# A change to a kernel

A Trainium2 kernel in raw Bass. Each change is traced through the code before it is run; then its result is given, and at the end why.

## The inputs

From the reference program:

~~~python
D_MODEL = 1024
BATCH = 1
SEQ = 256
DEPTH = 1
DEC_BATCH = 1
DEC_SEQ = 1024
PAST_LEN = 128
A_HEADS = 8
A_HEAD_DIM = 64
A_WIDTH = A_HEADS * A_HEAD_DIM
A_CONV = 5
A_CHUNK = 64
B_GROUPS = ((128, 1), (512, 4), (2048, 16))
B_HEADS_PER_GROUP = 4
B_HEADS = B_HEADS_PER_GROUP * len(B_GROUPS)
B_HEAD_DIM = 64
B_WIDTH = B_HEADS * B_HEAD_DIM
B_OUT_WIDTH = B_HEADS_PER_GROUP * B_HEAD_DIM
B_BLOCK = 64
N_EXPERTS = 16
D_EXPERT = 1024
CAPACITY_FACTOR = 2
EPS = 1e-6
NEG = -1e30
SPLIT_POINTS = (3 * A_WIDTH,
                4 * A_WIDTH,
                4 * A_WIDTH + 2 * A_HEADS,
                4 * A_WIDTH + 4 * A_HEADS,
                4 * A_WIDTH + 4 * A_HEADS + 3 * B_WIDTH)
IN_WIDTH = 4 * A_WIDTH + 4 * A_HEADS + 3 * B_WIDTH + 2 * D_MODEL
kernel_name = "hybrid_deltanet_dilated_attn_ec_moe_encoder"
_drawn_inputs = setup_inputs
def setup_inputs(seed: int = 0) -> dict:
    key = jax.random.key(seed)
    ks = jax.random.split(key, 20)
    f32 = jnp.float32
    nrm = lambda k, shape, scale: jax.random.normal(k, shape, f32) * scale
    dt0 = jnp.exp(jax.random.uniform(ks[6], (DEPTH, 2, A_HEADS), f32, math.log(1e-3), math.log(1e-1)))
    return {
        "x_prompt": nrm(ks[0], (BATCH, SEQ, D_MODEL), 1.0),
        "x_sample": nrm(ks[1], (DEC_BATCH, DEC_SEQ, D_MODEL), 1.0),
        "norm_mix": 1.0 + nrm(ks[2], (DEPTH, D_MODEL), 0.02),
        "w_in": nrm(ks[3], (DEPTH, D_MODEL, IN_WIDTH), D_MODEL ** -0.5),
        "conv_w": nrm(ks[4], (DEPTH, A_CONV, 3 * A_WIDTH), A_CONV ** -0.5),
        "a_log": jnp.log(jax.random.uniform(ks[5], (DEPTH, 2, A_HEADS), f32, 1.0, 16.0)),
        "dt_bias": dt0 + jnp.log(-jnp.expm1(-dt0)),
        "a_norm": 1.0 + nrm(ks[7], (DEPTH, A_HEAD_DIM), 0.02),
        "w_proj_a": nrm(ks[8], (DEPTH, A_WIDTH, D_MODEL), A_WIDTH ** -0.5),
        "w_proj_b": nrm(ks[9], (DEPTH, B_OUT_WIDTH, D_MODEL), B_OUT_WIDTH ** -0.5),
        "w_out": nrm(ks[10], (DEPTH, D_MODEL, D_MODEL), D_MODEL ** -0.5),
        "norm_ffn": 1.0 + nrm(ks[11], (DEPTH, D_MODEL), 0.02),
        "w_router": nrm(ks[12], (DEPTH, D_MODEL, N_EXPERTS), D_MODEL ** -0.5),
        "w_gate": nrm(ks[13], (DEPTH, N_EXPERTS, D_MODEL, D_EXPERT), D_MODEL ** -0.5),
        "w_up": nrm(ks[14], (DEPTH, N_EXPERTS, D_MODEL, D_EXPERT), D_MODEL ** -0.5),
        "w_down": nrm(ks[15], (DEPTH, N_EXPERTS, D_EXPERT, D_MODEL), D_EXPERT ** -0.5),
        "norm_final": 1.0 + nrm(ks[16], (D_MODEL,), 0.02),
    }
def setup_inputs(seed=0):
    import zlib
    import numpy as np
    out = dict(_drawn_inputs(seed))
    spreads = {}
    factors = {'norm_mix': 2.969, 'a_norm': 4.656, 'norm_ffn': 3.375, 'norm_final': 2.861}
    for name, (base, spread) in spreads.items():
        noise = np.random.default_rng([zlib.crc32(name.encode()), seed]).standard_normal(out[name].shape)
        drawn = base * np.exp(spread * noise) if base else spread * noise
        out[name] = __import__('jax').numpy.asarray(drawn.astype(out[name].dtype))
    for name, factor in factors.items():
        out[name] = (out[name] * factor).astype(out[name].dtype)
    return out
~~~

## The kernel

This version passes the check below. Parts that the changes do not touch are left out, as marked.

~~~python
from contextlib import ExitStack, contextmanager
from dataclasses import dataclass
import numpy as np
import concourse.bass as bass
from concourse import mybir
ALU = mybir.AluOpType
ACT = mybir.ActivationFunctionType
F32 = mybir.dt.float32
U32 = mybir.dt.uint32
AX = mybir.AxisListType
P = 128
D = 1024
KT = D // P
TS, TP = 1024, 256
T = TS + TP
NT = T // P
# ... lines 17 to 26 left out
    held = []
# ... lines 28 to 51 left out
        mm = pe.matmul(out, stationary[a], moving[b], start=(first and n == 0), stop=(last and n == len(pairs) - 1))
# ... lines 53 to 62 left out
    sb = lambda n, d: ctx.enter_context(nc.sbuf_tensor(n, [P, 2, KT, P], d))
    sem = nc.alloc_semaphore
# ... lines 65 to 67 left out
        sb = lambda n, s, d=F32: ctx.enter_context(nc.sbuf_tensor(n, s, d))
        ps = lambda n, s: ctx.enter_context(nc.psum_tensor(n, s, F32))
        sem = ctx.enter_context(signals(nc))
# ... lines 71 to 182 left out
        sb = lambda n, s, d=F32: ctx.enter_context(nc.sbuf_tensor(n, s, d))
        ps = lambda n, s: ctx.enter_context(nc.psum_tensor(n, s, F32))
        sem = ctx.enter_context(signals(nc))
# ... lines 186 to 197 left out
        eps = sb("ch_eps", [P, 1])
# ... lines 199 to 442 left out
    low = n if ORDER[n] >= TS // P else n + 1
# ... lines 444 to 448 left out
def keep_busy(pe, bank, ident, count):
    for _ in range(count):
        pe.matmul(bank, ident[:], ident[:], start=True, stop=True)
def phase_attention(nc, io, dr, ident, spare, begun):
    with ExitStack() as ctx:
        sb = lambda n, s, d=F32: ctx.enter_context(nc.sbuf_tensor(n, s, d))
        ps = lambda n, s: ctx.enter_context(nc.psum_tensor(n, s, F32))
        sem = ctx.enter_context(signals(nc))
# ... lines 457 to 460 left out
        bias = sb("at_bias", [P, BIASES, GH, WIN])
# ... lines 462 to 627 left out
                def exponentials(u):
                    t, g = u // 3, u % 3
                    b = t % LOADED_AHEAD
                    act.wait_ge(max_done, u + 1)
                    if u >= 2:
                        act.wait_ge(exp_done, u - 1)
                    act.activation(negmax[:, u % 2, :], stage[:, b, g, GH * HD:GH * HD + GH], ACT.Copy, scale=-1.0).then_inc(neg_done, 1)
                    act.wait_ge(neg_done, u + 1)
                    if u >= 3:
                        act.wait_ge(turned_done, u - 2)
                    for slot, h in enumerate(UNIT_HEADS):
                        e = act.activation(p[:, u % 3, slot, :], s[:, u % 2, slot, :], ACT.Exp, bias=negmax[:, u % 2, h:h + 1],
                                           accum_out=stage[:, b, g, GH * HD + GH + h:GH * HD + GH + h + 1])
                    e.then_inc(exp_done, 1)
# ... lines 642 to 712 left out
def phase_tokens(nc, io, dr, nT, nT_lo, ident, wbuf, w_ready):
    with ExitStack() as ctx:
        sb = lambda n, s, d=F32: ctx.enter_context(nc.sbuf_tensor(n, s, d))
        ps = lambda n, s: ctx.enter_context(nc.psum_tensor(n, s, F32))
        sem = ctx.enter_context(signals(nc))
# ... lines 718 to 722 left out
        bias = sb("dc_bias", [P, 2, HEADS])
# ... lines 724 to 733 left out
        rows = sb("sc_rows", [P, 2, 2 * NH, CH])
        cols = sb("sc_cols", [P, 2, 5, NH])
# ... lines 736 to 1105 left out
        for d, k, rows in parts:
# ... lines 1107 to 1129 left out
        for form, src in ((0, xt), (1, x)):
# ... lines 1131 to 1138 left out
RING = 4
# ... lines 1140 to 1147 left out
LOADED_EARLY = 2
LOADS = 7
LT, AT, QT, KD = range(4)
DELTA_SHAPES = dict(la=[P, 4, NH, CH], blk=[P, 2, NH, BLK], kv=[P, 2, NH, HD], cols=[P, 5, NH])
# ... lines 1152 to 1157 left out
        half = slice(HD * d, HD * d + HD)
# ... lines 1159 to 1171 left out
        for dst, name in zip(self.masks, ("mask16", "mask32", "spread", "eye64")):
# ... lines 1173 to 1179 left out
    sb = lambda n, shape: ctx.enter_context(nc.sbuf_tensor(n, shape, F32))
# ... lines 1181 to 1183 left out
def phase_delta(nc, io, dr, ident, begun, load_ahead):
    with ExitStack() as ctx:
        sb = lambda n, s, d=F32: ctx.enter_context(nc.sbuf_tensor(n, s, d))
        ps = lambda n, s: ctx.enter_context(nc.psum_tensor(n, s, F32))
        sem = ctx.enter_context(signals(nc))
# ... lines 1189 to 1191 left out
        cols = [*begun.cols, *(sb(f"dl_cols{r}", DELTA_SHAPES["cols"]) for r in range(LOADED_EARLY, RING))]
# ... lines 1193 to 1437 left out
EXPERTS = 16
CAP_S, CAP_P = 2 * TS // EXPERTS, 2 * TP // EXPERTS
SLOTS = CAP_S + CAP_P
HALF = 512
MIXER_WEIGHTS = 4
def shared_weights(nc, ctx, io):
    held = ctx.enter_context(nc.sbuf_tensor("weights", [P, HELD, KT, PIECE], F32))
    wide = [held[:, n:n + 2].rearrange("p s k c -> p (s k c)").rearrange("p (k c) -> p k c", c=D) for n in range(0, HELD, 2)]
    mixer = wide[0], wide[1][:, 0:2], wide[2:]
    mixer_ready = nc.alloc_semaphore("mixer_weights_ready")
    w_loaded = [nc.alloc_semaphore(f"expert_weights_{n}_loaded") for n in range(HELD)]
    def load_mixer(engine):
        rows = lambda w: w.rearrange("(k p) c -> p k c", p=P)
# ... lines 1451 to 1465 stand in the diff
        sem = ctx.enter_context(signals(nc))
        wa, wb, wo = weights
# ... lines 1468 to 1470 left out
        eps = sb("mg_eps", [P, 1])
# ... lines 1472 to 1478 left out
        st = sb("mg_st", [P, 2, 128])
# ... lines 1480 to 1484 left out
        mix_t = sb("mg_mix_t", [P, KT, P])
        x2 = sb("mg_x2", [P, 2, D])
        sqx = sb("mg_sqx", [P, D])
# ... lines 1488 to 1517 stand in the diff
            @block.sync
            def _(sp):
# ... lines 1520 to 1535 left out
                for c in range(NT + LAST):
                    if has(c + 1):
                        load(c + 1)
                    if has(c - 4):
# ... lines 1540 to 1544 left out
                        sp.dma_start(dr["hn"][r, :], hn[:, t % 2]).then_inc(hn_stored[t % 2], 16)
                    if has(c - 1):
                        t = c - 1
# ... lines 1548 to 1569 stand in the diff
                    pool.wait_ge(inputs[b], 64 * (t // 2 + 1))
# ... lines 1571 to 1577 left out
                    pool.tensor_tensor(heads, heads, bc_head(st[:, b, 0:HEADS]), ALU.mult).then_inc(S["on1"], 1)
                    pool.wait_ge(S["on1"], t + 1)
                    pool.tensor_tensor(heads, heads, again[:].unsqueeze(1).to_broadcast([P, HEADS, HD]), ALU.mult).then_inc(S["on2"], 1)
# ... lines 1581 to 1586 stand in the diff
                pe.wait_ge(weights_ready, 16 * MIXER_WEIGHTS)
# ... lines 1588 to 1622 left out
                def turn_in(t):
                    pe.wait_ge(S["on_done"], t + 1)
                    pe.wait_ge(S["ob_done"], t + 1)
                    if t >= 1:
# ... lines 1627 to 1632 stand in the diff
                        mm = pe.transpose(in_turned[:, 4 + k, :], ob[:, t % 2, k * P:(k + 1) * P], ident[:])
                    mm.then_inc(S["on_turned"], 1)
                def logits(t):
                    pe.wait_ge(S["hn_t"], t + 1)
                    if t >= 1:
                        pe.wait_ge(S["lexp"], t)
                    pe.wait_ge(S["on_t"], min(t + 4, NT))
# ... lines 1640 to 1645 stand in the diff
                    if has(c - 3):
# ... lines 1647 to 1678 stand in the diff
                        if t >= 1:
                            act.wait_ge(S["sqx"], t)
                        act.activation(sqx[:], x2[:, b], ACT.Square, accum_out=st[:, b, 64:65]).then_inc(S["sqx"], 1)
                        act.wait_ge(S["sqx"], t + 1)
# ... lines 1683 to 1695 stand in the diff
# ... lines 1696 to 1701 left out
                        act.activation(st[:, b, 0:8], st[:, b, 8:16], ACT.Exp, scale=-0.5).then_inc(S["rstd_on"], 1)
                        act.wait_ge(S["dm"], c + 1)
                        act.activation(st[:, b, 16:28], st[:, b, 16:28], ACT.Exp).then_inc(S["eatt"], 1)
# ... lines 1705 to 1710 stand in the diff
                        if t >= 2:
                            act.wait_ge(S["y_done"], 4 * (t - 1))
                        act.copy(mixin_t[:, t % 2], in_turned[:, 0:6, :]).then_inc(S["on_t"], 1)
            @block.vector
            def _(dve):
                dve.wait_ge(S["const"], 48)
                dve.wait_ge(S["eps"], 2)
                def one(name, at, ins):
                    ins.then_inc(S[name], 1)
                    dve.wait_ge(S[name], at)
# ... lines 1721 to 1729 left out
                    dve.tensor_tensor(gb_part[:], y[:, 1, :], gates[:, t % 3, D + h * 512:D + h * 512 + 512], ALU.mult).then_inc(S["gb"], 1)
                    dve.wait_ge(S["ga"], n)
                    dve.wait_ge(S["gb"], n)
                    one("mixed", n, dve.tensor_tensor(mix[:, b, cols], mix[:, b, cols], gb_part[:], ALU.add))
# ... lines 1734 to 1762 left out
                def residual(t, h):
                    b, cols = t % 2, slice(h * 512, h * 512 + 512)
                    if h == 0:
                        dve.wait_ge(x_loaded[b], 16 * (t // 2 + 1))
                        if t >= 2:
                            dve.wait_ge(S["hn"], t - 1)
                            dve.wait_ge(x2_stored[b], 16 * (t // 2))
                    dve.wait_ge(S["out_done"], 2 * t + h + 1)
                    dve.tensor_tensor(x2[:, b, cols], out[:, h, :], xin[:, b, cols], ALU.add).then_inc(S["x2"], 1)
                def normed(t):
                    b = t % 2
                    dve.wait_ge(S["rstd_x"], t + 1)
                    if t >= 2:
                        dve.wait_ge(S["hn_turned"], t - 1)
                        dve.wait_ge(hn_stored[b], 16 * (t // 2))
                    dve.scalar_tensor_tensor(out=hn[:, b], in0=x2[:, b], scalar=st[:, b, 66:67], in1=fgain[:], op0=ALU.mult, op1=ALU.mult).then_inc(S["hn"], 1)
                def highest(t):
                    o = t % 2
                    dve.wait_ge(S["logits"], t + 1)
                    one("lmax", t + 1, dve.tensor_reduce(st[:, o, 68:69], logit, AX.X, ALU.max))
                    dve.tensor_scalar(st[:, o, 69:70], st[:, o, 68:69], -1.0, None, ALU.mult).then_inc(S["lneg"], 1)
                def affinities(t):
                    o = t % 2
# ... lines 1786 to 1810 stand in the diff
                        normed(c - 4)
                    if has(c - 5):
                        affinities(c - 5)
                    if has(c - 2):
# ... lines 1815 to 1857 stand in the diff
HELD = 8
SPLIT = 5
# ... lines 1860 to 1879 stand in the diff
        ub = sb("ex_ub", [P, 2, SLOTS])
        yb = sb("ex_yb", [P, 2, SLOTS])
# ... lines 1882 to 1894 left out
        g_acc = ps("ex_g_acc", [P, 2, 512])
# ... lines 1896 to 1899 left out
# ... lines 1900 to 1908 stand in the diff
        xp_turned, xpt_hi, xpt_lo = sem("ex_xp_turned"), sem("ex_xpt_hi"), sem("ex_xpt_lo")
# ... lines 1910 to 1921 left out
        H = NT // FINAL_SLOTS
        LAST_ROWS = ((CAP_S, ys, gain_s), (CAP_P, yp, gain_p))
        def opens(e):
            return e % GANG == GANG - 1 and e + 1 < EXPERTS
# ... lines 1926 to 1942 stand in the diff
                sp.wait_ge(xp_turned, 2 * GANGS)
# ... lines 1944 to 1952 left out
# ... lines 1953 to 1969 stand in the diff
                    if e >= 1:
                        pool.wait_ge(scattered, 32 * e)
# ... lines 1972 to 1979 stand in the diff
                    if e % GANG == 1 and e // GANG + 1 < GANGS:
                        gather_prompt(e // GANG + 1)
# ... lines 1982 to 1992 left out
            def _(pe):
# ... lines 1994 to 2046 left out
                def turn_back(e, n):
# ... lines 2048 to 2056 left out
                            pe.wait_ge(xt_lo, 2 * (e + 2))
                    for k in range(KT):
                        mm = pe.transpose(turned[0:slots.stop - slots.start, k // 4, (k % 4) * P:(k % 4 + 1) * P], yt[:, k, slots], ident[:])
                    mm.then_inc(y_turned, 1)
                turn_in_prompt(0)
                pe.wait_ge(xpt_lo, 2)
                turn_in(0)
                for e in range(EXPERTS):
# ... lines 2065 to 2087 left out
            def _(act):
                def round_weights(i):
                    if i >= NP * EXPERTS:
                        return
                    act.wait_ge(w_loaded[i % HELD], 16 * (i // HELD + 1))
                    if i >= SPLIT:
                        act.wait_ge(used, i - SPLIT + 1)
                    act.copy(w_hi[:, i % SPLIT], held[:, i % HELD]).then_inc(w_rounded, 1)
# ... lines 2096 to 2135 left out
                def round_h(e, j):
                    act.wait_ge(h_done, 4 * e + j + 1)
# ... lines 2138 to 2145 stand in the diff
                    act.activation(dst[:, 0:HALF], turned[0:rows, 0, :], ACT.Copy, scale=gain[:, e:e + 1]).then_inc(ys_act, 1)
                def final_square(t):
# ... lines 2148 to 2152 left out
                    act.activation(squares, xall[:, t, :], ACT.Square, accum_out=ss[:, 0, t:t + 1]).then_inc(fn_sumsq, 1)
# ... lines 2154 to 2164 stand in the diff
                            down_half(e - 1, 3)
# ... lines 2166 to 2205 left out
            def _(dve):
                def split_weights(i):
                    if i >= NP * EXPERTS:
                        return
                    dve.wait_ge(w_rounded, i + 1)
                    rest(dve, w_lo[:, i % SPLIT], held[:, i % HELD], w_hi[:, i % SPLIT]).then_inc(w_split, 1)
# ... lines 2212 to 2240 left out
                def y_columns(e, j):
                    dve.wait_ge(yb_out, 4 * e + j + 1)
                    if j == 0 and e >= 1:
                        dve.wait_ge(y_turned, 2 * e)
# ... lines 2245 to 2252 stand in the diff
                    dve.tensor_scalar(dst[:, HALF:], turned[0:rows, 1, :], gain[:, e:e + 1], None, ALU.mult).then_inc(ys_dve, 1)
                def final_inverse(h):
                    cols = slice(H * h, H * h + H)
# ... lines 2256 to 2264 left out
                def add_rows(n):
# ... lines 2266 to 2268 left out
                    for half in range(2):
                        cols = slice(HALF * half, HALF * half + HALF)
                        last = dve.scalar_tensor_tensor(out=buf[:, cols], in0=turned[0:rows, half, :], scalar=gain[:, LAST_E:], in1=buf[:, cols], op0=ALU.mult, op1=ALU.add)
                    last.then_inc(rows_added, 1)
                def scale_rows(n):
# ... lines 2274 to 2276 left out
                    dve.tensor_scalar(here(1), here(0), 1.0 / D, EPS, ALU.mult, ALU.add).then_inc(rows_mean, 1)
                    dve.wait_ge(rows_mean, n + 1)
# ... lines 2279 to 2288 stand in the diff
                            y_columns(e - 1, 3)
# ... lines 2290 to 2323 left out
def layer(nc, io, y):
    dram = lambda n, s, d=F32: nc.dram_tensor(n, s, d, kind="Internal").ap()
    dr = dict(
        qkv_ch=dram("qkv_ch", [STEPS, HD, A_TILES * P // HD, CH]), qkv_tok=dram("qkv_tok", [T, A_TILES * P]),
        qk_att=dram("qk_att", [A_TILES * P, QK_COLS]), proj_tok=dram("proj_tok", [T, TOK_COLS]),
        cols=dram("cols", [T, 2 * COLS]), rows=dram("rows", [2, STEPS, 2 * HEADS, CH]),
# ... lines 2330 to 2336 stand in the diff
            with nc.sbuf_tensor("tk_w", [P, KT, TOK_BLOCK], F32) as token_w:
                token_w_ready = nc.alloc_semaphore("tk_w_ready")
                with ExitStack() as ctx:
                    weights = channel_weights(nc, ctx)
# ... lines 2341 to 2343 left out
        with ExitStack() as ctx:
            mixer, mixer_ready, load_mixer, held, w_loaded, load_expert = shared_weights(nc, ctx, io)
            with ExitStack() as delta_ctx:
# ... lines 2347 to 2354 stand in the diff
    tri = np.stack([same & (i[:, None] <= i[None]), same & (i[:, None] >= i[None]), same], 1)
# ... lines 2356 to 2358 left out
    return dict(ident=f(np.eye(P)), tri=f(tri), norm_power=f(power), headsum=f(same), att_distance=f(attention_distances()), **delta_constants())
# ... lines 2360 to 2377 left out
def kernel(**inputs):
# ... lines 2379 to 2382 left out
    io = {n[3:]: nc.dram_tensor(n, a.shape, mybir.dt.from_np(a.dtype), kind="ExternalInput").ap() for n, a in arrays.items()}
# ... lines 2384 to 2387 left out
~~~

## The check

Each version is built for the chip and then run in the instruction-level simulator with its race detector on. The run must end, and the outputs must be finite and agree with the reference within bounds. A version can fail by a data race, a semaphore race, a deadlock, NaN or inf, wrong values, a read of memory that it has not written, or a refusal by the build. The simulator fills memory that was never written with NaN and refuses most reads of bytes that still belong to an earlier tile. The race detector takes semaphore waits and drains, with what follows from them, as order. Queue order serves between TensorE's matmuls and transposes, except in the row-tile case below; on another engine it does not order a compute instruction's write after an earlier compute instruction's read, whatever the distance. It also counts as data races, when nothing orders them, two engines on one PSUM bank and 32-partition quadrant, reads included; two matmuls from different row tiles of one tiling mode into one bank and quadrant; and two Pool instructions in which different Q7 cores both read or both write the same 16 partitions, the cores being counted from each operand's start partition. A wait on an engine's compute instruction covers its earlier compute instructions. Most reads of SBUF or PSUM bytes last written under another tensor's name are refused, padding included.

## Change 1, to the kernel above

~~~diff
--- before.py
+++ after.py
@@ -1451,15 +1451,36 @@
         for dst, src in ((mixer[0], rows(io["w_proj_a"])), (mixer[1], rows(io["w_proj_b"])),
                          (mixer[2][0], rows(io["w_out"])[:, 0:4]), (mixer[2][1], rows(io["w_out"])[:, 4:])):
             engine.dma_start(dst, src).then_inc(mixer_ready, 16)
-    def load_expert(engine):
-        for n in range(HELD):
+    def load_expert(engine, pieces):
+        for n in pieces:
             engine.dma_start(held[:, n], io["w_expert"][0, n]).then_inc(w_loaded[n], 16)
     return mixer, mixer_ready, load_mixer, held, w_loaded, load_expert
+GANG = 4
+GANGS = EXPERTS // GANG
 LAST = 5
 ROUNDS = CAP_S // 8
 PROMPT_ROUNDS = CAP_P // 8
-HALVES = {"low": slice(0, EXPERTS), "high": slice(32, 32 + EXPERTS), "prompt": slice(64, 64 + EXPERTS)}
-def phase_merge(nc, io, dr, ident, weights, weights_ready, load_ahead):
+LOW_TILES = 5
+LOW_W, HIGH_W = LOW_TILES * P, TS - LOW_TILES * P
+ROWS_H, ROWS_P = slice(0, EXPERTS), slice(32, 32 + EXPERTS)
+LOW_AT_ONCE = {9: (0, 1, 2), 10: (1, 2, 3), 11: (1, 2, 3)}
+class Routing:
+    def __init__(self, nc, ctx):
+        sb = lambda n, s, d=F32: ctx.enter_context(nc.sbuf_tensor(n, s, d))
+        self.sample_idx = sb("rt_sample_idx", [CAP_S, EXPERTS], U32)
+        self.gang_idx = sb("rt_gang_idx", [GANG * CAP_P, GANGS], U32)
+        self.prompt_idx = sb("rt_prompt_idx", [CAP_P, EXPERTS], U32)
+        self.gain_s = sb("rt_gain_s", [CAP_S, EXPERTS])
+        self.gain_p = sb("rt_gain_p", [CAP_P, EXPERTS])
+        self.xs = sb("rt_xs", [CAP_S, D])
+        self.xp = sb("rt_xp", [GANG * CAP_P, D])
+        self.gathered = nc.alloc_semaphore("rt_gathered")
+        self.prompt_gathered = nc.alloc_semaphore("rt_prompt_gathered")
+    def gather(self, engine, dr, e):
+        return engine.indirect_dma_start(out=self.xs[:], out_offset=None, in_=dr["hn"], in_offset=bass.IndirectOffsetOnAxis(ap=self.sample_idx[:, e:e + 1], axis=0)).then_inc(self.gathered, 16)
+    def gather_prompt(self, engine, dr, g):
+        return engine.indirect_dma_start(out=self.xp[:], out_offset=None, in_=dr["hn"], in_offset=bass.IndirectOffsetOnAxis(ap=self.gang_idx[:, g:g + 1], axis=0)).then_inc(self.prompt_gathered, 16)
+def phase_merge(nc, io, dr, ident, weights, weights_ready, load_ahead, routing):
     with ExitStack() as ctx:
         sb = lambda n, s, d=F32: ctx.enter_context(nc.sbuf_tensor(n, s, d))
         ps = lambda n, s: ctx.enter_context(nc.psum_tensor(n, s, F32))
@@ -1488,30 +1509,35 @@
         hn = sb("mg_hn", [P, 2, D])
         hn_t = sb("mg_hn_t", [P, KT, P])
         aff = sb("mg_aff", [P, NT, EXPERTS])
-        afft = sb("mg_afft", [64 + EXPERTS, 512])
-        val = sb("mg_val", [64 + EXPERTS, CAP_S])
-        idx = sb("mg_idx", [64 + EXPERTS, CAP_S], U32)
+        low_aff = sb("mg_low_aff", [EXPERTS, LOW_W])
+        low_val = sb("mg_low_val", [EXPERTS, CAP_S])
+        low_idx = sb("mg_low_idx", [EXPERTS, CAP_S], U32)
+        high_aff = sb("mg_high_aff", [32 + EXPERTS, HIGH_W])
+        high_val = sb("mg_high_val", [32 + EXPERTS, CAP_S])
+        high_idx = sb("mg_high_idx", [32 + EXPERTS, CAP_S], U32)
         low_at = sb("mg_low_at", [EXPERTS, CAP_S])
         high_at = sb("mg_high_at", [EXPERTS, CAP_S])
-        high_val = sb("mg_high_val", [EXPERTS, CAP_S])
         from_low = sb("mg_from_low", [EXPERTS, CAP_S])
         best = sb("mg_best", [EXPERTS, CAP_S])
-        chosen = sb("mg_chosen", [EXPERTS, CAP_S], U32)
+        prompt_at = sb("mg_prompt_at", [EXPERTS, CAP_P])
+        prompt_val = sb("mg_prompt_val", [EXPERTS, CAP_P])
+        unused = sb("mg_unused", [P, 1])
         y = ps("mg_y", [P, 2, 512])
         out = ps("mg_out", [P, 2, 512])
         wide_turned = ps("mg_wide_turned", [P, KT, P])
         in_turned = ps("mg_in_turned", [P, KT, P])
         logit = in_turned[:, 6, 0:EXPERTS]
+        aff_turned = in_turned[:, 7, :]
+        listed = y[:, 0, :]
         S = {n: sem(f"mg_{n}") for n in (
             "osum", "sq", "sumsq", "ln_on", "rstd_on", "on1", "on2", "silu", "on_done", "m1", "m2", "dm", "eatt", "ed", "den", "rden", "wgt", "wv", "ob_done",
             "sig", "on_turned", "on_t", "y_done", "ga", "gb", "mixed", "mix_turned", "mix_t", "out_done", "x2", "sqx", "ln_x", "rstd_x", "hn", "hn_turned", "hn_t",
-            "logits", "lmax", "lneg", "lexp", "lrec", "aff", "sample_turned", "prompt_turned", "afft", "merge", "const", "eps")}
+            "logits", "lmax", "lneg", "lexp", "lrec", "aff", "aff_turned", "aff_taken", "ranked", "low_ranked", "merge", "chosen", "prompt_listed", "listed", "handed", "const", "eps", "ln_ready")}
         inputs = [sem(f"mg_inputs{b}") for b in range(2)]
         gates_in = [sem(f"mg_gates_in{b}") for b in range(3)]
         x_loaded = [sem(f"mg_x_loaded{b}") for b in range(2)]
         x2_stored = [sem(f"mg_x2_stored{b}") for b in range(2)]
         hn_stored = [sem(f"mg_hn_stored{b}") for b in range(2)]
-        chosen_stored = sem("mg_chosen_stored")
         def has(tile):
             return 0 <= tile < NT
         with nc.Block() as block:
@@ -1548,22 +1574,19 @@
                         if t >= 2:
                             sp.wait_ge(S["x2"], 2 * (t - 1))
                         sp.dma_start(xin[:, t % 2], io["x"][t * P:t * P + P, :]).then_inc(x_loaded[t % 2], 16)
-                    if c == NT + 2:
+                    if c == NT + 1:
+                        sp.wait_ge(S["y_done"], 4 * NT)
+                        load_ahead(sp, range(HELD // 2))
+                    if c == NT + 3:
                         sp.wait_ge(S["out_done"], 2 * NT)
-                        load_ahead(sp)
-                sp.wait_ge(S["merge"], MERGE_STEPS)
-                sp.dma_start(dr["idx"][:, 0:CAP_S], chosen[:]).then_inc(chosen_stored, 16)
-                sp.dma_start(dr["gate"][:, 0:CAP_S], best[:]).then_inc(chosen_stored, 16)
-                sp.dma_start(dr["idx"][:, CAP_S:], idx[HALVES["prompt"], CAP_S - CAP_P:]).then_inc(chosen_stored, 16)
-                sp.dma_start(dr["gate"][:, CAP_S:], val[HALVES["prompt"], CAP_S - CAP_P:]).then_inc(chosen_stored, 16)
-                sp.wait_ge(chosen_stored, 64)
+                        load_ahead(sp, range(HELD // 2, HELD))
                 for b in range(2):
                     sp.wait_ge(x2_stored[b], 16 * NT // 2)
                     sp.wait_ge(hn_stored[b], 16 * NT // 2)
             @block.gpsimd
             def _(pool):
                 pool.memset(eps[:], EPS).then_inc(S["eps"], 1)
-                pool.memset(afft[:], -1.0).then_inc(S["eps"], 1)
+                pool.memset(high_aff[:], -1.0).then_inc(S["eps"], 1)
                 pool.wait_ge(S["const"], 48)
                 for t in range(NT):
                     b = t % 2
@@ -1581,6 +1604,11 @@
                     pool.wait_ge(S["on2"], t + 1)
                     pool.wait_ge(S["silu"], t + 1)
                     pool.tensor_tensor(on[:, b], on[:, b], z[:, b], ALU.mult).then_inc(S["on_done"], 1)
+                for b in range(2):
+                    pool.wait_ge(hn_stored[b], 16 * NT // 2)
+                pool.wait_ge(S["handed"], 2)
+                routing.gather_prompt(pool, dr, 0)
+                routing.gather(pool, dr, 0)
             @block.tensor
             def _(pe):
                 pe.wait_ge(S["const"], 48)
@@ -1627,6 +1655,7 @@
                         pe.wait_ge(S["on_t"], t)
                     if t >= 4:
                         pe.wait_ge(S["lexp"], t - 3)
+                        pe.wait_ge(S["aff_taken"], t - 3)
                     for k in range(4):
                         pe.transpose(in_turned[:, k, :], on[:, t % 2, k * P:(k + 1) * P], ident[:])
                     for k in range(2):
@@ -1640,6 +1669,14 @@
                     for k in range(KT):
                         mm = pe.matmul(logit, hn_t[:, k, :], wr[:, k, :], start=(k == 0), stop=(k == KT - 1))
                     mm.then_inc(S["logits"], 1)
+                def turn_affinities(t):
+                    pe.wait_ge(S["aff"], t + 1)
+                    if t >= 1:
+                        pe.wait_ge(S["aff_taken"], t)
+                    rows = ROWS_P if t >= TS // P else ROWS_H
+                    pe.matmul(aff_turned[rows, :], aff[:, t, :], ident[:], start=True, stop=True).then_inc(S["aff_turned"], 1)
+                def wait_busy(count):
+                    keep_busy(pe, y[:, 1, 0:P], ident, count)
                 for c in range(NT + LAST):
                     if has(c - 2):
                         project_in(c - 2, 0)
@@ -1647,32 +1684,55 @@
                         turn_mix(c - 3)
                     if has(c - 2):
                         project_in(c - 2, 1)
+                    if 0 <= c - 5 < TS // P:
+                        turn_affinities(c - 5)
                     if has(c - 3):
                         project_out(c - 3, 0)
-                    if c - 5 == TS // P - 1:
-                        pe.wait_ge(S["aff"], TS // P)
-                        pe.wait_ge(S["mixed"], 2 * NT)
-                        for t in range(TS // P):
-                            rows = HALVES["low" if t < 4 else "high"]
-                            mm = pe.matmul(y[rows, 0, (t % 4) * P:(t % 4 + 1) * P], aff[:, t, :], ident[:], start=True, stop=True)
-                        mm.then_inc(S["sample_turned"], 1)
+                    if c == NT + 3:
+                        pe.wait_ge(S["gb"], 2 * NT)
+                        wait_busy(BUSY_NORMED)
                     if has(c - 4):
                         turn_normed(c - 4)
+                    if c == NT + 3:
+                        wait_busy(BUSY_COPY)
                     if has(c - 1):
                         turn_in(c - 1)
                     if has(c - 3):
                         project_out(c - 3, 1)
                     if has(c - 4):
+                        if 0 <= c - 5 < TS // P:
+                            pe.wait_ge(S["aff_taken"], c - 4)
                         logits(c - 4)
-                pe.wait_ge(S["aff"], NT)
                 for t in range(TS // P, NT):
-                    mm = pe.matmul(y[HALVES["prompt"], 1, (t - TS // P) * P:(t - TS // P + 1) * P], aff[:, t, :], ident[:], start=True, stop=True)
-                mm.then_inc(S["prompt_turned"], 1)
+                    turn_affinities(t)
+                    wait_busy(BUSY_TURNED)
+                wait_busy(BUSY_RANKS)
+                pe.wait_ge(S["prompt_listed"], 2)
+                few = ident[0:EXPERTS, 0:EXPERTS]
+                pe.matmul(listed[0:CAP_P, 32:48], prompt_at[:], few, start=True, stop=True)
+                for q in range(GANG):
+                    pe.matmul(listed[q * CAP_P:(q + 1) * CAP_P, 48:48 + GANGS], prompt_at[:], ident[0:EXPERTS, q:EXPERTS:GANG], start=True, stop=True)
+                pe.matmul(listed[0:CAP_P, 64:80], prompt_val[:], few, start=True, stop=True).then_inc(S["listed"], 1)
+                pe.wait_ge(S["merge"], MERGE_STEPS)
+                pe.matmul(listed[0:CAP_S, 0:16], low_at[:], few, start=True, stop=True)
+                pe.matmul(listed[0:CAP_S, 16:32], best[:], few, start=True, stop=True).then_inc(S["listed"], 1)
+                wait_busy(BUSY_GATHER)
             @block.scalar
             def _(act):
                 act.wait_ge(S["const"], 48)
                 act.wait_ge(S["eps"], 2)
+                def exponentials(t):
+                    o = t % 2
+                    act.wait_ge(S["lneg"], t + 1)
+                    act.activation(st[:, o, 72:88], logit, ACT.Exp, bias=st[:, o, 69:70], accum_out=st[:, o, 70:71]).then_inc(S["lexp"], 1)
+                def mix_out(t):
+                    act.wait_ge(S["mix_turned"], t + 1)
+                    act.copy(mix_t[:], wide_turned[:]).then_inc(S["mix_t"], 1)
+                last_sample = NT + 2
                 for c in range(NT + LAST):
+                    if c == last_sample:
+                        exponentials(c - 5)
+                        mix_out(c - 3)
                     if has(c - 4):
                         t, b = c - 4, c % 2
                         act.wait_ge(S["x2"], 2 * (t + 1))
@@ -1683,13 +1743,10 @@
                         act.activation(st[:, b, 65:66], st[:, b, 64:65], ACT.Ln, bias=eps[:], scale=1.0 / D).then_inc(S["ln_x"], 1)
                         act.wait_ge(S["ln_x"], t + 1)
                         act.activation(st[:, b, 66:67], st[:, b, 65:66], ACT.Exp, scale=-0.5).then_inc(S["rstd_x"], 1)
-                    if has(c - 5):
-                        t, o = c - 5, 1 - c % 2
-                        act.wait_ge(S["lneg"], t + 1)
-                        act.activation(st[:, o, 72:88], logit, ACT.Exp, bias=st[:, o, 69:70], accum_out=st[:, o, 70:71]).then_inc(S["lexp"], 1)
-                    if has(c - 3):
-                        act.wait_ge(S["mix_turned"], c - 2)
-                        act.copy(mix_t[:], wide_turned[:]).then_inc(S["mix_t"], 1)
+                    if has(c - 5) and c != last_sample:
+                        exponentials(c - 5)
+                    if has(c - 3) and c != last_sample:
+                        mix_out(c - 3)
                     if has(c):
                         b = c % 2
                         act.wait_ge(inputs[b], 64 * (c // 2 + 1))
@@ -1705,6 +1762,8 @@
                     if has(c - 4):
                         act.wait_ge(S["hn_turned"], c - 3)
                         act.copy(hn_t[:], wide_turned[:]).then_inc(S["hn_t"], 1)
+                    if c == last_sample:
+                        act.activation(unused[:], eps[:], ACT.Ln).then_inc(S["ln_ready"], 1)
                     if has(c - 1):
                         t = c - 1
                         act.wait_ge(S["on_turned"], t + 1)
@@ -1786,25 +1845,41 @@
                     dve.wait_ge(S["lexp"], t + 1)
                     one("lrec", t + 1, dve.reciprocal(st[:, o, 71:72], st[:, o, 70:71]))
                     dve.tensor_scalar(aff[:, t, :], st[:, o, 72:88], st[:, o, 71:72], None, ALU.mult).then_inc(S["aff"], 1)
-                steps = [0]
-                def afft_step(ins):
-                    steps[0] += 1
-                    one("afft", steps[0], ins)
-                def sample_in():
-                    dve.wait_ge(S["sample_turned"], 1)
-                    for half in ("low", "high"):
-                        afft_step(dve.tensor_copy(afft[HALVES[half], :], y[HALVES[half], 0, :]))
-                def prompt_in():
-                    dve.wait_ge(S["prompt_turned"], 1)
-                    afft_step(dve.tensor_copy(afft[HALVES["prompt"], 0:TP], y[HALVES["prompt"], 1, 0:TP]))
-                def eight_best(r):
-                    rows = slice(0, 32 + EXPERTS) if r < ROUNDS - PROMPT_ROUNDS else slice(0, 64 + EXPERTS)
-                    cols = slice(8 * r, 8 * r + 8)
-                    afft_step(dve.max(out=val[rows, cols], in_=afft[rows]))
-                    dve.max_index(out=idx[rows, cols], in_max=val[rows, cols], in_values=afft[rows])
-                    afft_step(dve.match_replace(out=afft[rows], in_to_replace=val[rows, cols], in_values=afft[rows], imm_value=-1.0))
-                taken = 0
-                for c in range(NT + LAST):
+                def take_affinities(t):
+                    dve.wait_ge(S["aff_turned"], t + 1)
+                    if t < LOW_TILES:
+                        dst, src = low_aff[:, t * P:(t + 1) * P], aff_turned[ROWS_H, :]
+                    elif t < TS // P:
+                        dst, src = high_aff[ROWS_H, (t - LOW_TILES) * P:(t - LOW_TILES + 1) * P], aff_turned[ROWS_H, :]
+                    else:
+                        dst, src = high_aff[ROWS_P, (t - TS // P) * P:(t - TS // P + 1) * P], aff_turned[ROWS_P, :]
+                    one("aff_taken", t + 1, dve.tensor_copy(dst, src))
+                low_rounds, high_rounds = [0], [0]
+                def low_best(count):
+                    for r in range(low_rounds[0], low_rounds[0] + count):
+                        cols = slice(8 * r, 8 * r + 8)
+                        one("low_ranked", 2 * r + 1, dve.max(out=low_val[:, cols], in_=low_aff[:]))
+                        found = dve.max_index(out=low_idx[:, cols], in_max=low_val[:, cols], in_values=low_aff[:])
+                        if r < ROUNDS - 1:
+                            one("low_ranked", 2 * r + 2, dve.match_replace(out=low_aff[:], in_to_replace=low_val[:, cols], in_values=low_aff[:], imm_value=-1.0))
+                        else:
+                            found.then_inc(S["low_ranked"], 1)
+                            dve.wait_ge(S["low_ranked"], 2 * r + 2)
+                    low_rounds[0] += count
+                def high_best(count):
+                    for r in range(high_rounds[0], high_rounds[0] + count):
+                        rows = ROWS_H if r < ROUNDS - PROMPT_ROUNDS else slice(0, ROWS_P.stop)
+                        cols = slice(8 * r, 8 * r + 8)
+                        one("ranked", 2 * r + 1, dve.max(out=high_val[rows, cols], in_=high_aff[rows]))
+                        found = dve.max_index(out=high_idx[rows, cols], in_max=high_val[rows, cols], in_values=high_aff[rows])
+                        if r < ROUNDS - 1:
+                            one("ranked", 2 * r + 2, dve.match_replace(out=high_aff[rows], in_to_replace=high_val[rows, cols], in_values=high_aff[rows], imm_value=-1.0))
+                        else:
+                            found.then_inc(S["ranked"], 1)
+                            dve.wait_ge(S["ranked"], 2 * r + 2)
+                    high_rounds[0] += count
+                for c in range(NT + 2):
+                    low_a, low_b, low_c = LOW_AT_ONCE.get(c, (0, 0, 0))
                     if has(c - 5):
                         highest(c - 5)
                     if has(c - 4):
@@ -1815,43 +1890,70 @@
                         gated(c - 2, 0)
                     if has(c):
                         statistics(c)
+                    low_best(low_a)
                     if has(c - 2):
                         gated(c - 2, 1)
+                    if has(c - 5):
+                        take_affinities(c - 5)
+                    low_best(low_b)
                     if has(c):
                         weighted(c)
-                    if c - 5 == TS // P - 1:
-                        sample_in()
                     if has(c - 3):
                         residual(c - 3, 0)
-                    for r in range(taken, {NT + 2: 2, NT + 3: 6}.get(c, taken)):
-                        eight_best(r)
-                        taken = r + 1
+                    low_best(low_c)
                     if has(c - 3):
                         residual(c - 3, 1)
-                prompt_in()
-                for r in range(taken, ROUNDS):
-                    eight_best(r)
-                low, high = HALVES["low"], HALVES["high"]
-                merges = [0]
+                last = TS // P - 1
+                highest(last)
+                affinities(last)
+                take_affinities(last)
+                high_best(2)
+                normed(NT - 2)
+                low_best(ROUNDS - low_rounds[0])
+                residual(NT - 1, 0)
+                high_best(4)
+                residual(NT - 1, 1)
+                high_best(1)
+                highest(NT - 2)
+                normed(NT - 1)
+                affinities(NT - 2)
+                take_affinities(NT - 2)
+                high_best(1)
+                highest(NT - 1)
+                high_best(1)
+                affinities(NT - 1)
+                dve.wait_ge(S["low_ranked"], 2 * ROUNDS)
+                dve.tensor_copy(low_at[:], low_idx[:]).then_inc(S["merge"], 1)
+                dve.wait_ge(S["merge"], 1)
+                dve.tensor_scalar(low_at[:], low_at[:], float(LOW_W), None, ALU.subtract).then_inc(S["merge"], 1)
+                high_best(ROUNDS - PROMPT_ROUNDS - high_rounds[0])
+                take_affinities(NT - 1)
+                high_best(PROMPT_ROUNDS)
+                merges = [2]
                 def merge_step(ins):
                     merges[0] += 1
                     one("merge", merges[0], ins)
-                dve.tensor_scalar(idx[HALVES["prompt"], CAP_S - CAP_P:], idx[HALVES["prompt"], CAP_S - CAP_P:], TS, None, ALU.add)
-                dve.tensor_copy(low_at[:], idx[low, :])
-                dve.tensor_copy(high_at[:], idx[high, ::-1])
-                merge_step(dve.tensor_copy(high_val[:], val[high, ::-1]))
-                dve.tensor_scalar(high_at[:], high_at[:], 512.0, None, ALU.add)
-                merge_step(dve.tensor_tensor(from_low[:], val[low, :], high_val[:], ALU.is_ge))
-                dve.tensor_tensor(best[:], val[low, :], high_val[:], ALU.max)
+                opposite = high_val[ROWS_H, ::-1]
+                dve.tensor_copy(high_at[:], high_idx[ROWS_H, ::-1])
+                dve.tensor_copy(prompt_at[:], high_idx[ROWS_P, CAP_S - CAP_P:])
+                dve.tensor_copy(prompt_val[:], high_val[ROWS_P, CAP_S - CAP_P:]).then_inc(S["prompt_listed"], 1)
+                merge_step(dve.tensor_tensor(from_low[:], low_val[:], opposite, ALU.is_ge))
+                dve.tensor_scalar(prompt_at[:], prompt_at[:], float(TS), None, ALU.add).then_inc(S["prompt_listed"], 1)
                 merge_step(dve.tensor_tensor(low_at[:], low_at[:], high_at[:], ALU.subtract))
                 merge_step(dve.tensor_tensor(low_at[:], low_at[:], from_low[:], ALU.mult))
-                merge_step(dve.tensor_tensor(low_at[:], low_at[:], high_at[:], ALU.add))
-                merge_step(dve.tensor_copy(chosen[:], low_at[:]))
+                dve.tensor_tensor(best[:], low_val[:], opposite, ALU.max)
+                merge_step(dve.scalar_tensor_tensor(out=low_at[:], in0=low_at[:], scalar=float(LOW_W), in1=high_at[:], op0=ALU.add, op1=ALU.add))
+                dve.wait_ge(S["listed"], 1)
+                dve.tensor_copy(routing.gang_idx[:], listed[:, 48:48 + GANGS]).then_inc(S["handed"], 1)
+                dve.wait_ge(S["listed"], 2)
+                dve.tensor_copy(routing.sample_idx[:], listed[:, 0:16]).then_inc(S["handed"], 1)
+                dve.tensor_copy(routing.prompt_idx[:], listed[0:CAP_P, 32:48])
+                dve.tensor_copy(routing.gain_s[:], listed[:, 16:32])
+                dve.tensor_copy(routing.gain_p[:], listed[0:CAP_P, 64:80])
 MERGE_STEPS = 6
+BUSY_NORMED, BUSY_COPY, BUSY_TURNED, BUSY_RANKS, BUSY_GATHER = 16, 4, 4, 40, 20
 DE = 1024
 FT = DE // P
-GANG = 4
-GANGS = EXPERTS // GANG
 PIECE = 2 * P
 PIECES = [(kind, j) for j in range(4) for kind in ("gate", "up")] + [("down", j) for j in range(4)]
 NP = len(PIECES)
@@ -1860,20 +1962,14 @@
 AHEAD = 3
 LAST_E = EXPERTS - 1
 FINAL_SLOTS = NT // 2
-def phase_experts(nc, io, dr, ident, held, w_loaded, y):
+def phase_experts(nc, io, dr, ident, held, w_loaded, routing, y):
     with ExitStack() as ctx:
         sb = lambda n, s, d=F32: ctx.enter_context(nc.sbuf_tensor(n, s, d))
         ps = lambda n, s: ctx.enter_context(nc.psum_tensor(n, s, F32))
         sem = ctx.enter_context(signals(nc))
         w_hi = sb("ex_w_rounded", [P, SPLIT, KT, PIECE], F32R)
         w_lo = sb("ex_w_rest", [P, SPLIT, KT, PIECE], F32R)
-        sample_idx = sb("ex_sample_idx", [CAP_S, EXPERTS], U32)
-        gang_idx = sb("ex_gang_idx", [GANG * CAP_P, GANGS], U32)
-        prompt_idx = sb("ex_prompt_idx", [CAP_P, EXPERTS], U32)
-        gain_s = sb("ex_gain_s", [CAP_S, EXPERTS])
-        gain_p = sb("ex_gain_p", [CAP_P, EXPERTS])
-        xs = sb("ex_xs", [CAP_S, D])
-        xp = sb("ex_xp", [GANG * CAP_P, D])
+        sample_idx, prompt_idx, gain_s, gain_p, xs, xp = (routing.sample_idx, routing.prompt_idx, routing.gain_s, routing.gain_p, routing.xs, routing.xp)
         xpt = sb("ex_xpt", [P, KT, 2, GANG * CAP_P], F32R)
         xt = sb("ex_xt", [P, KT, 2, SLOTS], F32R)
         gb = sb("ex_gb", [P, 2, SLOTS])
@@ -1900,9 +1996,7 @@
         first_half = lambda banks: banks[:, :, 0:SLOTS]
         other_half = lambda banks: banks[:, :, SLOTS:2 * SLOTS]
         down_banks = lambda j: (y_acc, g_acc, y_acc, u_acc)[j]
-        idx_first, idx_ready = sem("ex_idx_first"), sem("ex_idx_ready")
-        gains_ready = sem("ex_gains_ready")
-        gathered, prompt_gathered, scattered = sem("ex_gathered"), sem("ex_prompt_gathered"), sem("ex_scattered")
+        gathered, prompt_gathered, scattered = routing.gathered, routing.prompt_gathered, sem("ex_scattered")
         w_rounded, w_split = sem("ex_w_rounded_done"), sem("ex_w_split")
         used = sem("ex_used")
         x_turned, xt_hi, xt_lo, xt_prompt = sem("ex_x_turned"), sem("ex_xt_hi"), sem("ex_xt_lo"), sem("ex_xt_prompt")
@@ -1926,17 +2020,6 @@
         with nc.Block() as block:
             @block.sync
             def _(sp):
-                columns = lambda a: a.rearrange("e n -> n e")
-                sp.dma_start(sample_idx[:, 0:1], columns(dr["idx"][0:1, 0:CAP_S])).then_inc(idx_first, 16)
-                for q in range(GANG):
-                    sp.dma_start(gang_idx[q * CAP_P:(q + 1) * CAP_P, 0:1], columns(dr["idx"][q:q + 1, CAP_S:])).then_inc(idx_first, 16)
-                sp.dma_start(sample_idx[:, 1:], columns(dr["idx"][1:, 0:CAP_S]), allow_slow_non_contiguous=True).then_inc(idx_ready, 16)
-                by_gang = dr["idx"].rearrange("(g q) n -> q n g", q=GANG)
-                for q in range(GANG):
-                    sp.dma_start(gang_idx[q * CAP_P:(q + 1) * CAP_P, 1:], by_gang[q, CAP_S:, 1:], allow_slow_non_contiguous=True).then_inc(idx_ready, 16)
-                sp.dma_start(prompt_idx[:], columns(dr["idx"][:, CAP_S:]), allow_slow_non_contiguous=True).then_inc(idx_ready, 16)
-                sp.dma_start(gain_s[:], columns(dr["gate"][:, 0:CAP_S]), allow_slow_non_contiguous=True).then_inc(gains_ready, 16)
-                sp.dma_start(gain_p[:], columns(dr["gate"][:, CAP_S:]), allow_slow_non_contiguous=True).then_inc(gains_ready, 16)
                 for i in range(HELD, NP * EXPERTS):
                     sp.wait_ge(w_split, i - HELD + 1)
                     sp.dma_start(held[:, i % HELD], io["w_expert"][i // NP, i % NP]).then_inc(w_loaded[i % HELD], 16)
@@ -1953,17 +2036,11 @@
             @block.gpsimd
             def _(pool):
                 def gather(e):
-                    if e == 0:
-                        pool.wait_ge(idx_first, 16 * (1 + GANG))
-                    if e == 1:
-                        pool.wait_ge(idx_ready, 16 * (2 + GANG))
-                    if e >= 1:
-                        pool.wait_ge(x_turned, 2 * e)
-                    pool.indirect_dma_start(out=xs[:], out_offset=None, in_=dr["hn"], in_offset=bass.IndirectOffsetOnAxis(ap=sample_idx[:, e:e + 1], axis=0)).then_inc(gathered, 16)
+                    pool.wait_ge(x_turned, 2 * e)
+                    routing.gather(pool, dr, e)
                 def gather_prompt(g):
-                    if g >= 1:
-                        pool.wait_ge(xp_turned, 2 * g)
-                    pool.indirect_dma_start(out=xp[:], out_offset=None, in_=dr["hn"], in_offset=bass.IndirectOffsetOnAxis(ap=gang_idx[:, g:g + 1], axis=0)).then_inc(prompt_gathered, 16)
+                    pool.wait_ge(xp_turned, 2 * g)
+                    routing.gather_prompt(pool, dr, g)
                 def scatter(e):
                     pool.wait_ge(ys_act, 2 * (e + 1))
                     pool.wait_ge(ys_dve, 2 * (e + 1))
@@ -1972,8 +2049,6 @@
                     for buf, ix in ((ys, sample_idx), (yp, prompt_idx)):
                         pool.indirect_dma_start(out=dr["x2"], out_offset=bass.IndirectOffsetOnAxis(ap=ix[:, e:e + 1], axis=0), in_=buf[:], in_offset=None,
                                                 compute_op=ALU.add).then_inc(scattered, 16)
-                gather(0)
-                gather_prompt(0)
                 for e in range(EXPERTS):
                     if e + 1 < EXPERTS:
                         gather(e + 1)
@@ -2138,8 +2213,6 @@
                     act.copy(ht[:, 2 * j:2 * j + 2, 0, :], h[:]).then_inc(ht_hi, 1)
                 def y_out(e, n):
                     act.wait_ge(y_turned, 2 * e + n + 1)
-                    if n == 0 and e == 0:
-                        act.wait_ge(gains_ready, 32)
                     if n == 0 and e >= 1:
                         act.wait_ge(scattered, 32 * e)
                     rows, dst, gain = ((CAP_S, ys, gain_s), (CAP_P, yp, gain_p))[n]
@@ -2154,11 +2227,12 @@
                 def final_root(h):
                     act.wait_ge(fn_inverse, h + 1)
                     act.activation(ss[:, 2, H * h:H * h + H], ss[:, 1, H * h:H * h + H], ACT.Sqrt).then_inc(fn_rstd, 1)
-                for i in range(AHEAD):
-                    round_weights(i)
+                round_weights(0)
                 round_prompt(0)
                 take_prompt(0)
                 round_x(0)
+                for i in range(1, AHEAD):
+                    round_weights(i)
                 for e in range(EXPERTS):
                     for n in range(NP):
                         if n == 0 and e >= 1:
@@ -2245,8 +2319,6 @@
                     dve.tensor_tensor(yt[:, 2 * j:2 * j + 2, :], first_half(down_banks(j)), yb[:], ALU.add).then_inc(y_sum, 1)
                 def y_out(e, n):
                     dve.wait_ge(y_turned, 2 * e + n + 1)
-                    if n == 0 and e == 0:
-                        dve.wait_ge(gains_ready, 32)
                     if n == 0 and e >= 1:
                         dve.wait_ge(scattered, 32 * e)
                     rows, dst, gain = ((CAP_S, ys, gain_s), (CAP_P, yp, gain_p))[n]
@@ -2279,10 +2351,11 @@
                     dve.reciprocal(here(1), here(1)).then_inc(rows_inverse, 1)
                     dve.wait_ge(rows_rstd, n + 1)
                     dve.scalar_tensor_tensor(out=buf[:], in0=buf[:], scalar=here(2), in1=fgain[0:rows], op0=ALU.mult, op1=ALU.mult).then_inc(rows_scaled, 1)
-                for i in range(AHEAD):
-                    split_weights(i)
+                split_weights(0)
                 rest_prompt(0)
                 rest_x(0)
+                for i in range(1, AHEAD):
+                    split_weights(i)
                 for e in range(EXPERTS):
                     for n in range(NP):
                         if n == 0 and e >= 1:
@@ -2330,7 +2403,6 @@
         v_att=dram("v_att", [3, V_ROWS, GH * HD]), att_out=dram("att_out", [T, 3 * OUT_W]),
         laq=dram("laq", [STEPS, P, 3 * NH * CH]), diag=dram("diag", [STEPS, P, NH * BLK]), blocks=dram("blocks", [2, STEPS, P, NH * BLK]),
         o_delta=dram("o_delta", [2, T, NH * HD]), x2=dram("x2", [T, D]), hn=dram("hn", [T, D]),
-        idx=dram("idx", [EXPERTS, SLOTS], U32), gate=dram("gate", [EXPERTS, SLOTS]),
     )
     with nc.sbuf_tensor("identity", [P, P], F32) as ident:
         with nc.sbuf_tensor("normed", [P, KT, T], F32R) as normed, nc.sbuf_tensor("normed_rest", [P, KT, T], F32R) as normed_lo:
@@ -2347,8 +2419,9 @@
                 begun = early_loads(nc, delta_ctx)
                 phase_attention(nc, io, dr, ident, held, begun)
                 phase_delta(nc, io, dr, ident, begun, load_mixer)
-            phase_merge(nc, io, dr, ident, mixer, mixer_ready, load_expert)
-            phase_experts(nc, io, dr, ident, held, w_loaded, y)
+            routing = Routing(nc, ctx)
+            phase_merge(nc, io, dr, ident, mixer, mixer_ready, load_expert, routing)
+            phase_experts(nc, io, dr, ident, held, w_loaded, routing, y)
 def constants():
     i = np.arange(P)
     same = i[:, None] // CH == i[None] // CH
~~~

### Trace

1. Hunks in order.
 - `load_expert` takes `pieces`. `Routing` holds index, gain and gather tiles plus two semaphores.
 - `afft/val/idx` split into `low_*` [16,640] and `high_*` [48,384]. `aff_turned` becomes `in_turned[:, 7, :]` and `listed` becomes `y[:, 0, :]`.
 - SP: the weight preload is split in two, and the idx/gate DRAM stores go.
 - Pool: first gathers move here behind `handed` and `hn_stored`.
 - PE: `turn_affinities`, filler matmuls into `y[:, 1, 0:P]`, and two groups into `listed`.
 - ACT: step 12 is reordered and a dummy Ln added.
 - DVE: ranking is interleaved, then the merge, then copies out of `listed`.
 - Experts: index loads and their waits go, and the start order of rounding changes.
 - `layer`: idx/gate are dropped and `Routing` is built before the merge.

2. `load_ahead(sp, range(HELD // 2))` at c=11 waits `y_done` 40. Pieces 0..3 cover `wide[0]` and `wide[1]`, which hold w_proj_a and w_proj_b, used by the input projection only. Pieces 4..7 hold w_out and wait `out_done` 20 at c=13. Each half waits for its last reader.

3. Is bank 1 of `in_turned` (slots 4 to 7) shared safely? PE step c=t+5 runs `turn_affinities(t)`, which waits `aff` t+1, so highest(t) and the exponential of t are over. The previous `logits` had waited `on_t`, so ACT's copy of slots 0:6 is over too. `turn_in(t)` waits `lexp` t-3 and `aff_taken` t-3; at step 8, turn_in(7) waits `aff_taken` 4, which is take(3), turned earlier in that same step. `logits(c-4)` waits `aff_taken` c-4. All bank 1 accesses in the loop are ordered.

4. The tail: logits(9) is issued at c=13, then turn_affinities(8) waits `aff` 9. DVE runs affinities(8), take_affinities(8), one high round, and only then highest(9). ACT's exponential of 9 needs `lneg` 10, after that. turn_affinities(9) waits `aff` 10. No two engines meet here.

5. Can ACT's reordered c=12 deadlock? exponentials(7) needs `lneg` 8 from DVE's highest(7), after its loop of c=0..11. mix_out(9) needs turn_mix(9), which PE issues before turn_affinities(7). affinities(7) then gets `lexp` 8. normed(8) needs `rstd_x` 9, from the square ACT runs next, with residual(8) already done at c=11. residual(9,0) follows project_out(9,0). The chain advances with no cycle.

6. Ranking counts. Low rounds: 3+6+6=15, then `ROUNDS - 15` = 1. The first runs at c=9 after take_affinities(4), so all 640 columns are in. High rounds: 2+4+1+1+1=9, then 12-9=3, then 4 with rows 0:48. `high_aff` was memset to -1 by Pool, and DVE waits `eps` 2. Rows 32:48 are filled by take(8) and take(9) before round 12. Counts agree.

7. Fillers into `y[:, 1, 0:P]`: PE waits `gb` 20 first, and `gb` is the DVE instruction that reads `y[:, 1, :]`. `listed` lies in `y[:, 0]`, a different 2 KiB bank, so fillers never meet its readers.

8. Now `listed`, all in one bank. The first group writes columns 32:80 after `prompt_listed` 2 and increments `listed` to 1. Then PE does:
`pe.wait_ge(S["merge"], MERGE_STEPS)`
`pe.matmul(listed[0:CAP_S, 0:16], low_at[:], few, ...)`.
DVE's count: `merges = [2]`; `from_low` gives 3, the subtract 4, the multiply 5, the `scalar_tensor_tensor` 6. MERGE_STEPS is 6, so PE is released at the last merge step.

9. What does DVE do after merge reaches 6? It runs
`dve.wait_ge(S["listed"], 1)`
`dve.tensor_copy(routing.gang_idx[:], listed[:, 48:48 + GANGS]).then_inc(S["handed"], 1)`
and only then waits `listed` 2. So the gang copy reads bank `y[:, 0]` on all 128 partitions while PE, released by the same merge value, may write that bank on all 128 partitions.

10. Does anything order the pair? The DVE read follows `listed` 1, which is the first group's end; that orders it after the first group only. PE's second group waits `merge` 6, incremented before the read. PE never waits `handed`; its only waiter is Pool. `listed` 2 comes after the write and gates the later copies, not this one. No path runs either way.

11. Do the disjoint columns (0:32 against 48:52) save it? The Trainium skill's PSUM page says a TensorE write and a VectorE read on one bank and quadrant collide even at disjoint columns, and the check counts exactly this as a data race. With 128 partitions, all four quadrants are shared. Finding: an unordered PSUM bank conflict.

12. Remaining places. The later copies of `listed` follow `listed` 2, and PE has only bank 1 fillers after it. Pool gathers wait `handed` 2 and both `hn_stored`, so indices and rows are in place. The `listed` groups use operands from partition 0 with 16 contraction rows, and outputs start at 0, 32, 64, 96: legal. Expert waits removed with the loads lose only semaphores that are gone; `gather(e)` is now called with e at least 1.

13. Weighing: no build refusal or stall was found before the merge tail. The `gang_idx` copy against the second `listed` group lacks order on every schedule, so the race detector should report it. Wrong values or NaN would come only behind it. The forecast is a data race on the bank of `y[:, 0]`.

Verdict before the run: it fails with a data race (chance of passing: 4 in 100).

### Result

The version failed with a data race.

~~~text
PsumBankConflict: PSUM bank conflict (core 0): DVE READ(mg_y) and the earlier PE WRITE(mg_y) both use PSUM bank 0, partitions 0-31, and nothing orders them: the earlier instruction is PE instruction #9482 and engine DVE is only synchronized with PE instructions through #9480.
Prior Instruction I-12757 :  PE Matmult out=[dt.float32@mg_y_set+16:[[1024, 128], [1, 16]]] in=[dt.float32@identity_set:[[128, 16], [1, 16]], dt.float32@mg_best_set:[[128, 16], [1, 128]]] start_tensor_calc=True stop_tensor_calc=True tile_size=(32, 128) tile_position=(0, 0)  update:S[mg_listed]++1
Current Instruction I-13848 : DVE TensorCopy wait:S[mg_listed]>=1 out=[dt.uint32@rt_gang_idx_set:[[4, 128], [1, 4]]] in=[dt.float32@mg_y_set+48:[[1024, 128], [1, 4]]]  update:S[mg_handed]++1
~~~

## Trying a fix

Steps 8 to 11 found this. PE instruction #9482 is the second group's last matmul, `best` into `listed[0:CAP_S, 16:32]`. DVE's `gang_idx` copy reads columns 48:52 of the same bank, and its wait for `listed` 1 covers PE only through #9480, the first group.

~~~diff
--- before.py
+++ after.py
@@ -1715,4 +1715,5 @@
                 pe.matmul(listed[0:CAP_P, 64:80], prompt_val[:], few, start=True, stop=True).then_inc(S["listed"], 1)
                 pe.wait_ge(S["merge"], MERGE_STEPS)
+                pe.wait_ge(S["handed"], 1)
                 pe.matmul(listed[0:CAP_S, 0:16], low_at[:], few, start=True, stop=True)
                 pe.matmul(listed[0:CAP_S, 16:32], best[:], few, start=True, stop=True).then_inc(S["listed"], 1)
~~~

PE now starts the second group only after the `gang_idx` copy has raised `handed` to 1. That copy needs `listed` 1, already issued by PE, so no cycle arises. The second `handed` increment needs `listed` 2 and so follows PE's wait; Pool's wait for 2 is unchanged. Later copies follow `listed` 2, and the fillers use bank 1. The remaining risk is a fault in the expert phase that this race hid. Chance of passing: 88 in 100.

The patched version passed the check.

The run confirms the cause, and the check found no second fault behind it; the patched version was not run on a chip. The patch cures the fault: it adds the missing order from the `gang_idx` read to the second group and keeps both groups. It gives up only the overlap of those two. DVE could instead wait for `listed` 2 before the `gang_idx` copy, which no run tested.

## Why change 1 failed

The deciding rule comes from the check's text and the Trainium skill's PSUM page: two engines may not touch one bank and 32-partition quadrant unordered, even at disjoint columns. Before the change no PE group wrote a list into this bank: the choices left DVE through SBUF tiles and DRAM stores, so no such pair existed.

A chip could be harmed too, when the two accesses overlap in time: the skill page measured such a write and read overlapping as `PSUM_COLLISION`, status 1004, with mostly wrong data for the reader, here gather indices (not run).

The trace in hindsight. The forecast was right, and steps 8 to 11 decided it.

Step 1 is false in one shape: "`afft/val/idx` split into `low_*` [16,640] and `high_*` [48,384]" fits only `low_aff` and `high_aff`; the `val` and `idx` tiles are [16,128] and [48,128]. Step 8's "columns 32:80" is only the span of the first group, which does not write columns 52:64. Nothing later rested on either.

The counts of step 6 (15 low rounds plus 1, 9 high plus 3 plus 4) and the merge counts of step 8 (3, 4, 5, 6) hold.

The patched version keeps the ranking, the reordered ACT step and the split preload unchanged, and it passed with them.

To carry over. When several PE groups and their DVE readers share one PSUM bank, check that each later PE write and each read of an earlier group that share a 32-partition quadrant are ordered, whichever comes first; a PE wait on a count that DVE raises before that read does not order them, and disjoint columns do not excuse it.
